# A change to a kernel

A Trainium2 kernel in Tile. Each change is traced through the code before it is run; then its result is given, and at the end why.

## The inputs

From the reference program:

~~~python
D_MODEL = 2048
BATCH = 1
SEQ = 256
DEPTH = 2
CHUNK = 128
EPS = 1e-6
D_FF = 4 * D_MODEL
N_RET_LAYERS = (DEPTH + 1) // 2
N_MLSTM_LAYERS = DEPTH // 2
RET_HEADS = D_MODEL // 256
RET_DK = D_MODEL // RET_HEADS
RET_QK = RET_HEADS * RET_DK
RET_V = 2 * D_MODEL
RET_DV = RET_V // RET_HEADS
RET_IN = 2 * RET_QK + 2 * RET_V
ROPE_BASE = 10000.0
ML_HEADS = 8
ML_QK = D_MODEL // 2
ML_DQK = ML_QK // ML_HEADS
ML_V = D_MODEL
ML_DV = ML_V // ML_HEADS
ML_IN = 2 * ML_QK + 2 * ML_V + 2 * ML_HEADS
GATE_SOFTCAP = 15.0
kernel_name = "hybrid_retention_mlstm_sqrelu_sandwich"
_drawn_inputs = setup_inputs
def setup_inputs(seed: int = 0) -> dict:
    key = jax.random.key(seed)
    ks = jax.random.split(key, 12)
    f32 = jnp.float32
    x = jax.random.normal(ks[0], (BATCH, SEQ, D_MODEL), f32)
    positions = jnp.broadcast_to(jnp.arange(SEQ, dtype=jnp.int32), (BATCH, SEQ))
    norm_g = 1.0 + 0.05 * jax.random.normal(ks[1], (DEPTH, 4, D_MODEL), f32)
    ret_w_in = jax.random.normal(ks[2], (N_RET_LAYERS, D_MODEL, RET_IN), f32) * D_MODEL ** -0.5
    ret_w_out = jax.random.normal(ks[3], (N_RET_LAYERS, RET_V, D_MODEL), f32) * RET_V ** -0.5
    mlstm_w_in = jax.random.normal(ks[4], (N_MLSTM_LAYERS, D_MODEL, ML_IN), f32) * D_MODEL ** -0.5
    i_bias = 0.1 * jax.random.normal(ks[5], (N_MLSTM_LAYERS, ML_HEADS), f32)
    f_bias = jnp.linspace(3.0, 6.0, ML_HEADS, dtype=f32)[None, :] \
        + 0.1 * jax.random.normal(ks[6], (N_MLSTM_LAYERS, ML_HEADS), f32)
    mlstm_b_gate = jnp.concatenate([i_bias, f_bias], axis=-1)
    mlstm_norm_g = 1.0 + 0.05 * jax.random.normal(ks[7], (N_MLSTM_LAYERS, ML_V), f32)
    mlstm_w_out = jax.random.normal(ks[8], (N_MLSTM_LAYERS, ML_V, D_MODEL), f32) * ML_V ** -0.5
    mlp_w1 = jax.random.normal(ks[9], (DEPTH, D_MODEL, D_FF), f32) * D_MODEL ** -0.5
    mlp_w2 = jax.random.normal(ks[10], (DEPTH, D_FF, D_MODEL), f32) * D_FF ** -0.5
    return {"x": x, "positions": positions, "norm_g": norm_g,
            "ret_w_in": ret_w_in, "ret_w_out": ret_w_out,
            "mlstm_w_in": mlstm_w_in, "mlstm_b_gate": mlstm_b_gate,
            "mlstm_norm_g": mlstm_norm_g, "mlstm_w_out": mlstm_w_out,
            "mlp_w1": mlp_w1, "mlp_w2": mlp_w2}
def setup_inputs(seed=0):
    import zlib
    import numpy as np
    out = dict(_drawn_inputs(seed))
    spreads = {}
    factors = {}
    for name, (base, spread) in spreads.items():
        noise = np.random.default_rng([zlib.crc32(name.encode()), seed]).standard_normal(out[name].shape)
        drawn = base * np.exp(spread * noise) if base else spread * noise
        out[name] = jnp.asarray(drawn.astype(out[name].dtype))
    for name, factor in factors.items():
        out[name] = (out[name] * factor).astype(out[name].dtype)
    return out
~~~

## The kernel

This version passes the check below. Parts that the changes do not touch are left out, as marked.

~~~python
from contextlib import ExitStack
import numpy as np
import concourse.bass as bass
import concourse.tile as tile
from concourse import mybir
from concourse.masks import make_identity
from concourse._compat import with_exitstack
F32 = mybir.dt.float32
F32R = mybir.dt.float32r
BF16 = mybir.dt.bfloat16
I32 = mybir.dt.int32
AF = mybir.ActivationFunctionType
ALU = mybir.AluOpType
AX = mybir.AxisListType
PSUM = bass.MemoryType.PSUM
P = 128
D = 2048
KT = D // P
S = 256
EPS = 1e-6
MAGIC = 12582912.0
TWO_PI = float(np.float32(2.0 * np.pi))
HALF = float(np.float32(0.49999997))
KA = 2
KB = 2 * KA
UN = 4 // KA
CE = KA * 512
KG = 4 * KA
SPLIT = 9
RAW = 4
# ... lines 31 to 34 left out
NV = 11
NG = 3
PACE = 1.5
X0 = 9
XN = 1
WARM = 14
EARLY = 4
RH, RV = 8, 4096
MV, MG = 2048, 6144
def inv_two_pi_parts(n):
    parts, rest = [], 0.15915494309189533576888376337251436
    for _ in range(n):
        m, e = np.frexp(rest)
        p = np.ldexp(np.floor(m * 4096.0), int(e) - 12)
        parts.append(float(np.float32(p)))
        rest -= p
    return parts
@with_exitstack
def trunk(ctx, tc, x, xt, positions, gcols, grows, w_rqk, w_rvg, w_ro, w_mqk, w_mvo, w_mg, b_gate,
          mg_cols, w_mo, w1a, w1b, w2, inv_freq, decay, out):
    nc = tc.nc
    const = ctx.enter_context(tc.tile_pool(name="const", bufs=1))
    wp = ctx.enter_context(tc.tile_pool(name="wp", bufs=SPLIT))
    work = ctx.enter_context(tc.tile_pool(name="work", bufs=1))
    small = ctx.enter_context(tc.tile_pool(name="small", bufs=3))
    dram = ctx.enter_context(tc.tile_pool(name="dram", bufs=1, space=bass.MemoryType.DRAM))
    psA = ctx.enter_context(tc.tile_pool(name="psA", bufs=4, space=PSUM))
    psB = ctx.enter_context(tc.tile_pool(name="psB", bufs=4, space=PSUM))
    gc_0 = const.tile([P, KT], F32, name="gc_0")
    nc.scalar.dma_start(out=gc_0, in_=gcols[:, 0:KT])
    gc_sb = const.tile([P, 2, 4, KT], F32, name="gc_sb")
    nc.gpsimd.dma_start(out=gc_sb.rearrange("p a b k -> p (a b k)"), in_=gcols)
    ident = const.tile([P, P], F32, name="ident")
    make_identity(nc, ident)
    neg_half = const.tile([P, 4], F32, name="neg_half")
    nc.gpsimd.memset(neg_half, -0.5)
    ones = const.tile([P, 2, 2, 2], F32, name="ones")
    nc.gpsimd.memset(ones, 1.0)
    x_sb = const.tile([P, 2, D], F32, name="x_sb")
    yacc = const.tile([P, 2, D], F32, name="yacc")
    hT_room = const.tile([P, 128 + KT * 2 * S], F32R, name="hT")
    hT = hT_room[:, 72:72 + KT * 2 * S].rearrange("p (k s) -> p k s", s=2 * S)
    rs = const.tile([P, 2, 2], F32, name="rs")
    rrow = const.tile([P, S], F32, name="rrow")
    xt_sb = [work.tile([P, KT // 2, S], F32, tag="zT", name="xt_sb", bufs=2) for _ in range(2)]
    def load_xt(k0, k1, queue):
        queue.dma_start(out=xt_sb[k0 // 8][:, k0 % 8:(k1 - 1) % 8 + 1, :], in_=xt[:, k0:k1, :])
    def load_x(t, nb):
        sl = slice(nb * 512, (nb + 1) * 512)
        nc.sync.dma_start(out=x_sb[:, t, sl], in_=x[t * P:(t + 1) * P, sl])
    mg_sb = const.tile([P, KT], F32, name="mg_sb")
    nc.gpsimd.dma_start(out=mg_sb, in_=mg_cols)
    bg_sb = const.tile([8, 2], F32, name="bg_sb")
# ... lines 88 to 91 left out
    def chunk(load):
        loads.append(load)
        return len(loads) - 1
    def step(fn, *ids):
        steps.append((ids, fn))
    now = [0]
    due = []
    def later(delay, fn):
        due.append((now[0] + delay, fn))
    def load_w(w):
        return lambda raw, queue: queue.dma_start(out=raw, in_=w)
    def mm_a(ps, xt, kt0, t, w, first, last, cols=slice(0, 512)):
        wh = w[0].rearrange("p (t c) -> p t c", c=512)
        wl = w[1].rearrange("p (t c) -> p t c", c=512)
        for i in range(KA):
            xh = xt[:, kt0 + i, t * P:(t + 1) * P]
            xl = xt[:, kt0 + i, S + t * P:S + (t + 1) * P]
            nc.tensor.matmul(ps, xh, wh[:, i, cols], start=first and i == 0, stop=False)
            nc.tensor.matmul(ps, xh, wl[:, i, cols], start=False, stop=False)
            nc.tensor.matmul(ps, xl, wh[:, i, cols], start=False, stop=last and i == KA - 1)
    def upper_b(ps, xt, kt0, wh, first, last):
        wh = wh.rearrange("p (t c) -> p t c", c=256)
        for i in range(KB):
            for j in range(2):
                nc.tensor.matmul(ps[j], wh[:, i, j * P:(j + 1) * P], xt[:, kt0 + i, :],
                                 start=first and i == 0, stop=last and i == KB - 1)
    def lower_b(ps, xt, kt0, wl):
        wl = wl.rearrange("p (t c) -> p t c", c=256)
        for i in range(KB):
            for j in range(2):
                nc.tensor.matmul(ps[j][:, 0:S], wl[:, i, j * P:(j + 1) * P], xt[:, kt0 + i, 0:S],
                                 start=False, stop=False)
    def halves(dst, ps):
        nc.scalar.copy(dst, ps[:, S:2 * S])
        nc.vector.tensor_tensor(dst, ps[:, 0:S], dst, op=ALU.add)
    def acc_tile():
        return psA.tile([P, 512], F32, tag="acc", name="acc")
    def block_a(w, evac, skew=False, before=None, tile=acc_tile):
        n = KT // KA
        ids = [chunk(load_w(w[c])) for c in range(n)]
        box = {}
        def part(t, c, ws):
            if c == 0:
                box[t] = tile()
            mm_a(box[t], hT, KA * c, t, ws[0], c == 0, c == n - 1)
        def opening(c, ws):
            wh, wl = (w.rearrange("p (t c) -> p t c", c=512) for w in ws[0])
            if c == 0:
                for t in range(2):
                    box[t] = tile()
            for low, w in ((0, wh), (S, wh), (0, wl)):
                for i in range(KA):
                    for t in range(2):
                        nc.tensor.matmul(box[t], hT[:, KA * c + i, low + t * P:low + (t + 1) * P], w[:, i],
                                         start=c + i + low == 0 and w is wh, stop=False)
        def upper(t, c, w):
            for i in range(KA):
                xh = hT[:, KA * c + i, t * P:(t + 1) * P]
                for low in range(2):
                    nc.tensor.matmul(box[t], xh, w[low][:, i * 512:(i + 1) * 512],
                                     start=c + i + low == 0, stop=False)
        def lower(t, c, w):
            for i in range(KA):
                nc.tensor.matmul(box[t], hT[:, KA * c + i, S + t * P:S + (t + 1) * P],
                                 w[0][:, i * 512:(i + 1) * 512], start=False, stop=False)
        if skew:
            for t in range(2):
                for c in range(n):
                    def go(ws, t=t, c=c):
                        if c == 0:
                            box[t] = tile()
                            upper(t, 0, ws[0])
                        elif c == 1:
                            upper(t, 1, ws[1])
                            lower(t, 0, ws[0])
                            lower(t, 1, ws[1])
                        else:
                            part(t, c, ws)
                        if c == n - 1:
                            evac(box[t], t)
                    step(go, *(ids[0:2] if c == 1 else [ids[c]]))
        else:
            for c in range(n):
                if before is not None:
                    step(lambda ws, c=c: before(c))
                def go(ws, c=c):
                    if c < EARLY and before is not None:
                        opening(c, ws)
                    else:
                        for t in range(2):
                            part(t, c, ws)
                    if c == n - 1:
                        for t in range(2):
                            evac(box[t], t)
                step(go, ids[c])
    def block_b(w, evac, between={}):
        n = KT // KB
        ids = [chunk(load_w(w[c])) for c in range(n)]
        box = []
        turns = (((0, 0),), ((0, 1), (1, 0)), ((1, 1), (1, 2), (1, 3)), ((0, 2), (0, 3)))
        for k, turn in enumerate(turns):
            used = sorted({c for _, c in turn})
            def go(ws, k=k, turn=turn, used=used):
                if not box:
                    box.extend([acc_tile(), acc_tile()])
                for low, c in turn:
                    w = ws[used.index(c)][low]
                    if low:
                        lower_b(box, hT, KB * c, w)
                    else:
                        upper_b(box, hT, KB * c, w, c == 0, c == n - 1)
                if k == len(turns) - 1:
                    evac(box)
            step(go, *[ids[c] for c in used])
            if k in between:
                step(lambda ws, f=between[k]: f())
    def out_slice(w, zt, first, between={}):
        for nb in range(4):
            box = {}
            for c in range(UN):
                i = chunk(load_w(w[nb, c]))
                def go(ws, nb=nb, c=c, box=box):
                    z = zt()
                    for t in range(2):
                        if c == 0:
                            box[t] = acc_tile()
                        mm_a(box[t], z, KA * c, t, ws[0], c == 0, c == UN - 1)
                    if c < UN - 1:
                        return
                    for t in range(2):
                        dst = yacc[:, t, nb * 512:(nb + 1) * 512]
                        if first:
                            nc.scalar.copy(dst, box[t])
                        else:
                            nc.vector.tensor_tensor(dst, box[t], dst, op=ALU.add)
                step(go, i)
                if UN * nb + c in between:
                    step(lambda ws, f=between[UN * nb + c]: f())
    def out_last(w, zt, layer, which, gcol, final):
        ids = [[chunk(load_w(w[nb, c])) for c in range(UN)] for nb in range(4)]
        state = {"ps": {}, "ss": {}}
        def finish(t, i, lo, hi):
            last = hi == D
            if last:
                pre = small.tile([P, 1], F32, tag="v", name="pre")
                nc.vector.tensor_reduce(pre, state["ss"][t][:, 0:i], axis=AX.X, op=ALU.add)
                nc.vector.tensor_scalar(pre, pre, 1.0 / D, EPS, op0=ALU.mult, op1=ALU.add)
            y = yacc[:, t, lo:hi]
            nc.vector.tensor_tensor(y, state["ps"][t][:, 0:hi - lo], y, op=ALU.add)
            g = state["rows"][lo // 1024][:, lo % 1024:(hi - 1) % 1024 + 1]
            ss = state["ss"][t][:, i:i + 1]
            if not last:
                later(1, lambda: (square_sum(y, ss),
                                  nc.gpsimd.tensor_tensor(y, y, g, op=ALU.mult)))
            else:
                square_sum(y, ss)
                m = small.tile([P, 1], F32, tag="m", name="m")
                nc.vector.scalar_tensor_tensor(m, ss, 1.0 / D, pre, op0=ALU.mult, op1=ALU.add)
                r = small.tile([P, 1], F32, tag="r", name="r")
                nc.gpsimd.tensor_tensor(r, m, neg_half[:, 0:1], op=ALU.pow)
                nc.vector.tensor_tensor(y, y, g, op=ALU.mult)
                residual(t, r, gcol, final)
        def piece(ts, i, lo, hi):
            nb, cols = lo // 512, slice(lo % 512, (hi - 1) % 512 + 1)
            for c in range(UN):
                def go(ws, c=c):
                    z = zt()
                    if lo == 0 and c == 0:
                        if 0 in ts:
                            load_rows(state, layer, which)
                        for t in ts:
                            state["ss"][t] = small.tile([P, 5], F32, tag="ss", name="ss")
                    for t in ts:
                        if c == 0:
                            state["ps"][t] = acc_tile()
                        mm_a(state["ps"][t][:, 0:hi - lo], z, KA * c, t, ws[0], c == 0, c == UN - 1, cols)
                    if c == UN - 1:
                        for t in ts:
                            finish(t, i, lo, hi)
# ... lines 271 to 278 left out
    def load_rows(state, layer, which):
        rows = []
        for i, tag in enumerate(("vh", "vb")):
            r = work.tile([P, 1032 if tag == "vh" else 1024], F32, tag=tag, name="rows")
            nc.gpsimd.dma_start(
                out=r[:, 0:1024],
                in_=grows[layer:layer + 1, which, i * 1024:(i + 1) * 1024].partition_broadcast(P))
            rows.append(r)
        state["rows"] = rows
    def split_scaled(src, r, h, l):
        nc.scalar.mul(h, src, r)
        nc.vector.scalar_tensor_tensor(l, src, r, h.bitcast(F32), op0=ALU.mult, op1=ALU.subtract)
    def weigh(ps, w, j):
        pt = work.tile([P, 384], F32, tag="rs", name="pt")
        nc.vector.tensor_tensor(pt, ps, w, op=ALU.mult)
        h = work.tile([P, 384], F32R, tag="s%d" % j, name="pth")
        l = work.tile([P, 384], F32R, tag="s%d" % (2 + j), name="ptl")
        nc.scalar.copy(h, pt)
        nc.vector.tensor_tensor(l, pt, h.bitcast(F32), op=ALU.subtract)
        return h, l
    def mm_pv(ps, pt, sl, vh, vl, first, last):
        nc.tensor.matmul(ps, pt[0][:, sl], vh, start=first, stop=False)
        nc.tensor.matmul(ps, pt[0][:, sl], vl, start=False, stop=False)
        nc.tensor.matmul(ps, pt[1][:, sl], vh, start=False, stop=last)
    def warm_up():
        a = small.tile([P, 1], F32, tag="v", name="warm")
        nc.vector.memset(a, 0.0)
        nc.scalar.mul(a, a, 1.0)
        b = work.tile([P, 512], BF16, tag="rc", name="idle")
        nc.vector.memset(b, 0.0)
        ps = psA.tile([P, 512], F32, tag="acc", name="idle_ps")
        for _ in range(WARM):
            nc.tensor.matmul(ps, b[:, 0:P], b, start=True, stop=True)
    def square_sum(src, acc):
        junk = work.tile([P, 512], BF16, tag="rc", name="junk")
        nc.scalar.activation(junk[:, 0:src.shape[-1]], src, AF.Square, accum_out=acc)
    def rstd_many(ss, n, k):
        m = small.tile([P, k], F32, tag="mm", name="mm")
        nc.vector.tensor_scalar(m, ss, 1.0 / n, EPS, op0=ALU.mult, op1=ALU.add)
        r = small.tile([P, k], F32, tag="rm", name="rm")
        nc.gpsimd.tensor_tensor(r, m, neg_half[:, 0:k], op=ALU.pow)
        return r
    def rstd_of(ss, n, parts=4, out=None):
        v = small.tile([P, 1], F32, tag="v", name="v")
        if parts > 1:
            nc.vector.tensor_reduce(v, ss, axis=AX.X, op=ALU.add)
            ss = v
        m = small.tile([P, 1], F32, tag="m", name="m")
        nc.vector.tensor_scalar(m, ss, 1.0 / n, EPS, op0=ALU.mult, op1=ALU.add)
        if out is None:
            out = small.tile([P, 1], F32, tag="r", name="r")
        nc.gpsimd.tensor_tensor(out, m, neg_half[:, 0:1], op=ALU.pow)
        return out
    def residual(t, r, gcol, final):
        def add(nb):
            sl = slice(nb * 512, (nb + 1) * 512)
            if final and t and nb == 0:
                nc.scalar.mul(yacc[:, t, sl], yacc[:, t, sl], r)
                nc.gpsimd.tensor_tensor(x_sb[:, t, sl], yacc[:, t, sl], x_sb[:, t, sl], op=ALU.add)
            else:
                nc.vector.scalar_tensor_tensor(x_sb[:, t, sl], yacc[:, t, sl], r, x_sb[:, t, sl],
                                               op0=ALU.mult, op1=ALU.add)
# ... lines 341 to 349 left out
        if not final:
            pre_norm(t, gcol, D1 if t else D0)
            if t == 0:
                held.update(range(now[0], now[0] + 5))
                slow.update(range(now[0] + 5, now[0] + 15))
    def pre_norm(t, gcol, delays):
        for nb in range(4):
            later(delays[nb], lambda nb=nb: turn_x(t, nb, gcol))
        later(delays[4], lambda: norm(t))
    def turn_x(t, nb, gcol):
        transpose_split(x_sb[:, t, nb * 512:(nb + 1) * 512], hT, 4 * nb, t, gcol)
    def norm(t):
        ss = small.tile([P, 4], F32, tag="ss2", name="ss2")
        for nb in range(4):
            later(nb, lambda nb=nb: square_sum(x_sb[:, t, nb * 512:(nb + 1) * 512], ss[:, nb:nb + 1]))
        def finish():
            rstd_of(ss, D, out=rs[:, t, 0:1])
            nc.gpsimd.tensor_scalar(rs[:, t, 1:2], rs[:, t, 0:1], 0.5, None, op0=ALU.mult)
        later(5, finish)
    def row_scale():
        ps = psB.tile([P, S], F32, tag="b", name="rr")
        for t in range(2):
            nc.tensor.matmul(ps[:, t * P:(t + 1) * P], rs[:, t, 0:1].broadcast_to([P, P]), ident,
                             start=True, stop=True)
        nc.scalar.copy(rrow, ps)
    def transpose_split(src, dst, kt0, t, gcol=None):
        ps = psB.tile([P, 4, P], F32, tag="b", name="tr")
        for i in range(4):
            nc.tensor.transpose(ps[:, i, :], src[:, i * P:(i + 1) * P], ident)
        hs = slice(t * P, (t + 1) * P)
        ls = slice(S + t * P, S + (t + 1) * P)
        if gcol is None:
            h = dst[:, kt0:kt0 + 4, hs]
            nc.scalar.copy(h, ps)
            nc.vector.tensor_tensor(dst[:, kt0:kt0 + 4, ls], ps, h.bitcast(F32), op=ALU.subtract)
        else:
            for i in range(4):
                nc.scalar.mul(dst[:, kt0 + i, hs], ps[:, i, :], gcol[:, kt0 + i:kt0 + i + 1])
            for i in range(4):
                h = dst[:, kt0 + i, hs]
                g = gcol[:, kt0 + i:kt0 + i + 1]
                nc.vector.scalar_tensor_tensor(dst[:, kt0 + i, ls], ps[:, i, :], g, h.bitcast(F32),
                                               op0=ALU.mult, op1=ALU.subtract)
    def z_tile():
        return work.tile([P, 4, 2 * S], F32R, tag="zT", name="zT", bufs=2)
    cos = const.tile([P, S], F32, name="cos")
    sin = const.tile([P, S], F32, name="sin")
    inv = small.tile([P, 1], F32, tag="inv", name="inv", bufs=1)
    nc.gpsimd.dma_start(out=inv, in_=inv_freq)
    pos_i = work.tile([P, S], I32, tag="z", name="pos_i", bufs=2)
    nc.gpsimd.dma_start(out=pos_i, in_=positions.partition_broadcast(P))
    def make_rotary():
        def tmp(nm):
            tag = {"ang": "s0", "al": "s2", "acc": "s3", "rnd": "q", "frac": "rs"}[nm]
            return work.tile([P, S], F32, tag=tag, name=nm)
        ang = tmp("ang")
        nc.vector.tensor_copy(ang, pos_i)
        nc.vector.tensor_scalar(ang, ang, inv, None, op0=ALU.mult)
        ahr = work.tile([P, S], F32R, tag="s1", name="ahr")
        nc.vector.tensor_copy(ahr, ang)
        ah = ahr.bitcast(F32)
        al = tmp("al")
        nc.vector.tensor_tensor(al, ang, ah, op=ALU.subtract)
        p = inv_two_pi_parts(5)
        acc = tmp("acc")
        rnd = tmp("rnd")
        nc.vector.tensor_scalar(acc, ah, p[4], None, op0=ALU.mult)
        for src, c in ((al, p[3]), (ah, p[3]), (al, p[2])):
            nc.vector.scalar_tensor_tensor(acc, src, c, acc, op0=ALU.mult, op1=ALU.add)
        frac = tmp("frac")
        def fold(src, c):
            nc.vector.tensor_scalar(rnd, src, c, MAGIC, op0=ALU.mult, op1=ALU.add)
            nc.vector.tensor_scalar(rnd, rnd, MAGIC, None, op0=ALU.subtract)
            nc.vector.scalar_tensor_tensor(frac, src, c, rnd, op0=ALU.mult, op1=ALU.subtract)
            nc.vector.tensor_tensor(acc, acc, frac, op=ALU.add)
        def angle(dst, shift):
            if shift:
                nc.vector.tensor_scalar(acc, acc, shift, None, op0=ALU.add)
            nc.vector.tensor_scalar(rnd, acc, MAGIC, None, op0=ALU.add)
            nc.vector.tensor_scalar(rnd, rnd, MAGIC, None, op0=ALU.subtract)
            nc.vector.tensor_tensor(frac, acc, rnd, op=ALU.subtract)
            nc.vector.tensor_scalar(frac, frac, HALF, -HALF, op0=ALU.min, op1=ALU.max)
            nc.scalar.activation(dst, frac, AF.Sin, scale=TWO_PI)
        for n, (src, c) in enumerate(((ah, p[2]), (al, p[1]), (ah, p[1]), (al, p[0]), (ah, p[0]))):
            later(2 + n, lambda src=src, c=c: fold(src, c))
        later(8, lambda: angle(sin, 0.0))
        later(9, lambda: angle(cos, 0.25))
        later(10, scale_rotary)
    def scale_rotary():
        row_scale()
        nc.vector.tensor_tensor(cos, cos, rrow, op=ALU.mult)
        nc.vector.tensor_tensor(sin, sin, rrow, op=ALU.mult)
    def spread(scores, values, turn, first, last):
        def go():
            values()
            later(4, lambda: turn(0))
            later(5 if last else 6, lambda: turn(1))
        return {0: scores, 2: go} if last else {2: scores, 5: go} if first else {1: scores, 3: go}
    def retention_phase(layer):
        live = [dict() for _ in range(RH)]
        def v_evac(h):
            def go(ps, t):
                if t == 0:
                    live[h]["vh"] = work.tile([P, 1032], F32R, tag="vh", name="vh")
                    live[h]["vl"] = work.tile([P, 1032], F32R, tag="vl", name="vl")
                sl = slice(t * 512, (t + 1) * 512)
                split_scaled(ps, rs[:, t, 0:1], live[h]["vh"][:, sl], live[h]["vl"][:, sl])
            return go
        def g_evac(h):
            def go(ps, t):
                if t == 0:
                    live[h]["g"] = work.tile([P, 1024], F32, tag="vb", name="g")
                nc.scalar.activation(live[h]["g"][:, t * 512:(t + 1) * 512], ps, AF.Silu,
                                     scale=rs[:, t, 0:1])
            return go
        def qk_evac(h, nm, scale):
            def go(ps):
                a = work.tile([P, 2, S], F32, tag="rc", name="rc")
                b = work.tile([P, 2, S], F32, tag="rs", name="rs")
                r = work.tile([P, 2, S], F32, tag=nm, name=nm)
                for j in range(2):
                    halves(r[:, j], ps[j])
                    for dst, f in ((a, cos), (b, sin)):
                        if scale == 1.0:
                            nc.vector.tensor_tensor(dst[:, j], r[:, j], f, op=ALU.mult)
                        else:
                            nc.vector.scalar_tensor_tensor(dst[:, j], r[:, j], scale, f,
                                                           op0=ALU.mult, op1=ALU.mult)
                nc.gpsimd.tensor_tensor(r[:, 0, :], a[:, 0, :], b[:, 1, :], op=ALU.subtract)
                nc.gpsimd.tensor_tensor(r[:, 1, :], a[:, 1, :], b[:, 0, :], op=ALU.add)
                live[h][nm] = r
                if nm == "q":
                    dc = work.tile([P, 384], F32, tag="w", name="dc", bufs=2)
                    nc.gpsimd.dma_start(out=dc, in_=decay[h])
                    live[h]["dc"] = dc
            return go
        def attn(h, last=False):
            L = live[h]
            def scores():
                ps = psB.tile([P, 384], F32, tag="b", name="sc")
                for m, n0, n1, c0 in ((0, 0, 256, 0), (1, 128, 256, 256)):
                    for d in range(2):
                        nc.tensor.matmul(ps[:, c0:c0 + n1 - n0], L["k"][:, d, m * P:(m + 1) * P],
                                         L["q"][:, d, n0:n1], start=d == 0, stop=d == 1)
                L["pt"] = weigh(ps, L["dc"], h % 2)
            def values():
                mv = small.tile([P, 2, 2], F32, tag="mv", name="mv")
                pv = []
                for t in range(2):
                    ps = psB.tile([P, 512], F32, tag="b", name="pv")
                    pairs = ((0, 0),) if t == 0 else ((128, 0), (256, 1))
                    for i, (c, m) in enumerate(pairs):
                        sl = slice(m * 512, (m + 1) * 512)
                        mm_pv(ps, L["pt"], slice(c, c + P), L["vh"][:, sl], L["vl"][:, sl],
                              i == 0, i == len(pairs) - 1)
                    pv.append(ps)
                for t in range(2):
                    st = small.tile([P, 6], F32, tag="st", name="st")
                    nc.vector.bn_stats(st, pv[t])
                    nc.vector.bn_aggr(mv[:, t, :], st)
                r = rstd_many(mv[:, :, 1], 1.0, 2)
                def scale():
                    L["z"] = []
                    for t in range(2):
                        z = work.tile([P, 512], F32, tag="z", name="z", bufs=2)
                        nc.vector.tensor_scalar(z, pv[t], mv[:, t, 0:1], r[:, t:t + 1],
                                                op0=ALU.subtract, op1=ALU.mult)
                        nc.vector.tensor_tensor(z, z, L["g"][:, t * 512:(t + 1) * 512], op=ALU.mult)
                        L["z"].append(z)
                later(1, scale)
            def turn(t):
                if t == 0:
                    L["zT"] = z_tile()
                transpose_split(L["z"][t], L["zT"], 0, t)
            return spread(scores, values, turn, h == 0, last)
        def in_v(h):
            block_a(w_rvg[h], v_evac(h))
        def in_g(h):
            block_a(w_rvg[RH + h], g_evac(h))
        def in_qk(h, between={}):
            block_b(w_rqk[h], qk_evac(h, "q", 1.0), between)
            block_b(w_rqk[RH + h], qk_evac(h, "k", 0.0625), {k - 4: f for k, f in between.items()})
        v_evac0, g_evac0 = v_evac(0), g_evac(0)
        def start(c):
            for low in range(2):
                for kt in (2 * c, 2 * c + 1):
                    src = xt_sb[kt // 8][:, kt % 8, :]
                    g = gc_0[:, kt:kt + 1]
                    if low:
                        nc.vector.scalar_tensor_tensor(hT[:, kt, S:2 * S], src, g, hT[:, kt, 0:S].bitcast(F32),
                                                       op0=ALU.mult, op1=ALU.subtract)
                    elif c < EARLY:
                        nc.vector.tensor_scalar(hT[:, kt, 0:S], src, g, None, op0=ALU.mult)
                    else:
                        nc.scalar.mul(hT[:, kt, 0:S], src, g)
            if c == 0:
                later(N0, lambda: norm(0))
                later(N1, lambda: norm(1))
        block_a(w_rvg[0], lambda ps, t: later(NV, lambda: v_evac0(ps, t)), before=start,
                tile=lambda: psB.tile([P, 512], F32, tag="b", name="acc0"))
        step(lambda ws: make_rotary())
        block_a(w_rvg[RH], lambda ps, t: later(NG, lambda: g_evac0(ps, t)))
        in_qk(0)
        for h in range(1, RH):
# ... lines 554 to 561 left out
    def mlstm_phase(layer):
        G = 4
# ... lines 564 to 569 left out
                def go(ws, c=c):
                    if c == 0:
                        box.append(acc_tile())
                    wh = ws[0][0].rearrange("p (t c) -> p t c", c=P)
                    for i in range(KG):
                        nc.tensor.matmul(box[0], wh[:, i], hT[:, KG * c + i, :], start=c + i == 0,
                                         stop=c == n - 1 and i == KG - 1)
                    if c == n - 1:
                        gate_math(box[0])
# ... lines 579 to 583 left out
        def gate_math(ps):
            tags = {"e": "s0", "u": "s1", "d": "s2", "ln": "s3", "ig": "rc", "fg": "rs", "M": "s1",
                    "bc": "s2", "a": "s0", "mo": "s3", "ab": "rs"}
            def t8(nm):
                return work.tile([P, S], F32, tag=tags[nm], name=nm)[0:8]
            one8 = work.tile([P, P], F32, tag="z", name="one8", bufs=2)[0:8]
            nc.gpsimd.memset(one8, 1.0)
            b15 = small.tile([8, 2], F32, tag="b15", name="b15", bufs=1)
            nc.vector.tensor_scalar(b15, bg_sb, 1.0 / 15.0, None, op0=ALU.mult)
            ig, fg = t8("ig"), t8("fg")
            raw = work.tile([P, S], F32, tag="s0", name="graw")
            low = work.tile([P, S], F32, tag="s1", name="glow")
# ... lines 596 to 623 left out
            mn = small.tile([8, 1], F32, tag="mn", name="mn", bufs=1)
# ... lines 625 to 628 left out
            Md = dram.tile([8, S], F32, name="Md")
            nc.gpsimd.dma_start(out=Md, in_=M)
            gt.update(a=a, ab=ab, Md=Md, mo=mo)
        def gate_cols():
            ps = psB.tile([P, 5, 8], F32, tag="b", name="gc")
            for i, src in enumerate((gt["a"][:, 0:P], gt["a"][:, P:S], gt["ab"],
                                     gt["mo"][:, 0:P], gt["mo"][:, P:S])):
                nc.tensor.transpose(ps[:, i, :], src, ident[0:8, 0:8])
            ac = const.tile([P, 3, 8], F32, name="ac")
            en = const.tile([P, 2, 8], F32, name="en")
            nc.vector.tensor_copy(ac, ps[:, 0:3, :])
            nc.scalar.activation(en, ps[:, 3:5, :], AF.Exp, scale=-1.0)
            gt.update(ac=ac, en=en)
            live[0]["load_m"]()
        def v_evac(g):
            def go(ps, t):
                if t == 0:
                    for nm, one in (("vh", 1.0), ("vl", 0.0)):
                        v = work.tile([P, 1032], F32R, tag=nm, name=nm)
                        live[g][nm] = v.rearrange("p (t h c) -> p t h c", t=2, h=2)
                        nc.gpsimd.tensor_scalar(live[g][nm][:, :, :, 256:258], ones, one, None,
                                                op0=ALU.mult)
                split_scaled(ps.rearrange("p (h c) -> p h c", h=2), rs[:, t, 0:1],
                             live[g]["vh"][:, t, :, 0:256], live[g]["vl"][:, t, :, 0:256])
            return go
        def o_evac(g):
            def go(ps, t):
                if t == 0:
                    live[g]["o"] = work.tile([P, 1024], F32, tag="vb", name="o")
                o = live[g]["o"][:, t * 512:(t + 1) * 512]
                nc.scalar.activation(o, ps, AF.Tanh, scale=rs[:, t, 1:2])
                nc.gpsimd.tensor_scalar(o, o, 0.5, 0.5, op0=ALU.mult, op1=ALU.add)
            return go
        def qk_evac(g, nm, scale):
            def go(ps):
                r = work.tile([P, 2, S], F32, tag=nm, name=nm)
                for j in range(2):
                    halves(r[:, j], ps[j])
                    if scale is None:
                        nc.vector.tensor_tensor(r[:, j], r[:, j], rrow, op=ALU.mult)
                    else:
                        nc.vector.scalar_tensor_tensor(r[:, j], r[:, j], scale, rrow,
                                                       op0=ALU.mult, op1=ALU.mult)
                live[g][nm] = r
            return go
        def attn(g):
            L = live[g]
            def load_m():
                L["w"] = []
                for j in range(2):
                    h = 2 * g + j
                    w = work.tile([P, 384], F32, tag="w", name="w", bufs=2)
                    m = gt["Md"][h:h + 1, :]
                    nc.gpsimd.dma_start(out=w[:, 0:S], in_=m.partition_broadcast(P))
                    nc.gpsimd.dma_start(out=w[:, S:384], in_=m[:, P:S].partition_broadcast(P))
                    L["w"].append(w)
            def weights():
                for j in range(2):
                    h = 2 * g + j
                    w = L["w"][j]
                    for i, c0 in enumerate((0, 256, 128)):
                        nc.scalar.activation(w[:, c0:c0 + P], w[:, c0:c0 + P], AF.Exp,
                                             bias=gt["ac"][:, i, h:h + 1], scale=-1.0)
                        if i < 2:
                            nc.gpsimd.affine_select(w[:, c0:c0 + P], w[:, c0:c0 + P], pattern=[[1, P]],
                                                    compare_op=ALU.is_ge, fill=0.0, base=0,
                                                    channel_multiplier=-1)
            def scores():
                weights()
                L["pt"] = []
                for j in range(2):
                    ps = psB.tile([P, 384], F32, tag="b", name="sc")
                    for m, n0, n1, c0 in ((0, 0, 256, 0), (1, 128, 256, 256)):
                        nc.tensor.matmul(ps[:, c0:c0 + n1 - n0], L["k"][:, j, m * P:(m + 1) * P],
                                         L["q"][:, j, n0:n1], start=True, stop=True)
                    L["pt"].append(weigh(ps, L["w"][j], j))
            def values():
                pv = []
                for t in range(2):
                    for j in range(2):
                        ps = psB.tile([P, 512], F32, tag="b", name="pv")
                        pairs = ((0, 0),) if t == 0 else ((128, 0), (256, 1))
                        for i, (c, m) in enumerate(pairs):
                            mm_pv(ps[:, 0:258], L["pt"][j], slice(c, c + P), L["vh"][:, m, j, :],
                                  L["vl"][:, m, j, :], i == 0, i == len(pairs) - 1)
                        pv.append(ps)
                d = small.tile([P, 4], F32, tag="d", name="d")
                for i, ps in enumerate(pv):
                    t, h = i // 2, 2 * g + i % 2
                    di = d[:, i:i + 1]
                    nc.vector.tensor_scalar(di, ps[:, 256:257], -1.0, gt["en"][:, t, h:h + 1],
                                            op0=ALU.mult, op1=ALU.max)
                    nc.vector.tensor_tensor(di, ps[:, 256:257], di, op=ALU.max)
                nc.vector.reciprocal(d, d)
                ss = small.tile([P, 4], F32, tag="ssh", name="ssh")
                for i, ps in enumerate(pv):
                    junk = work.tile([P, 512], BF16, tag="rc", name="junk")
                    nc.scalar.activation(junk[:, 0:256], ps[:, 0:256], AF.Square, scale=d[:, i:i + 1],
                                         accum_out=ss[:, i:i + 1])
                def scale():
                    r = rstd_many(ss, 256.0, 4)
                    nc.gpsimd.tensor_tensor(r, r, d, op=ALU.mult)
                    def finish():
                        L["z"] = []
                        for t in range(2):
                            z = work.tile([P, 512], F32, tag="z", name="z", bufs=2)
                            for j in range(2):
                                i = 2 * t + j
                                o = L["o"][:, t * 512 + j * 256:t * 512 + (j + 1) * 256]
                                nc.vector.scalar_tensor_tensor(z[:, j * 256:(j + 1) * 256],
                                                               pv[i][:, 0:256], r[:, i:i + 1], o,
                                                               op0=ALU.mult, op1=ALU.mult)
                            L["z"].append(z)
                    later(1, finish)
                later(1, scale)
            def turn(t):
                if t == 0:
                    L["zT"] = z_tile()
                transpose_split(L["z"][t], L["zT"], 0, t, mg_sb[:, 4 * g:4 * g + 4])
            def values_next():
                values()
                if g + 1 < G:
                    live[g + 1]["load_m"]()
            L["load_m"] = load_m
            return spread(scores, values_next, turn, g == 0, g == G - 1)
        def in_v(g, skew=False):
            block_a(w_mvo[g], v_evac(g), skew)
        def in_o(g):
            block_a(w_mvo[4 + g], o_evac(g))
        def in_qk(g, between={}):
            block_b(w_mqk[g], qk_evac(g, "q", None), between)
            block_b(w_mqk[4 + g], qk_evac(g, "k", float(np.float32(128.0 ** -0.5))),
                    {k - 4: f for k, f in between.items()})
        parts = [attn(g) for g in range(G)]
        in_v(0, skew=True)
        gates()
# ... lines 765 to 767 left out
        for g in range(1, G):
            in_qk(g, parts[g - 1])
            in_v(g)
            in_o(g)
            if g < G - 1:
                out_slice(w_mo[g - 1], lambda g=g: live[g - 1]["zT"], g == 1)
        out_slice(w_mo[G - 2], lambda: live[G - 2]["zT"], False, parts[G - 1])
        out_last(w_mo[G - 1], lambda: live[G - 1]["zT"], layer, 1,
                 gc_sb[:, layer, 2, :], False)
    def mlp_phase(layer, final):
        NS = 16
        a, b = w1b[layer], w2[layer]
        mids = [None] * NS
        first = {}
        def evac_rows(ps, t):
            r = work.tile([P, 512], F32, tag="z", name="r", bufs=2)
            nc.scalar.activation(r, ps, AF.Relu, scale=rs[:, t, 0:1])
            nc.vector.tensor_tensor(r, r, r, op=ALU.mult)
            first[t] = r
        def turn():
            mids[0] = z_tile()
            for t in range(2):
                transpose_split(first[t], mids[0], 0, t)
        def evac_cols(s, half):
            def go(ps):
                if half == 0:
                    mids[s] = z_tile()
                r = work.tile([P, 2, S], F32, tag="rc", name="r")
                for j in range(2):
                    halves(r[:, j], ps[j])
                    nc.vector.scalar_tensor_tensor(r[:, j], r[:, j], 0.0, rrow, op0=ALU.max, op1=ALU.mult)
                r2 = work.tile([P, 2, S], F32, tag="rs", name="r2")
                nc.gpsimd.tensor_tensor(r2, r, r, op=ALU.mult)
                h = mids[s][:, 2 * half:2 * half + 2, 0:S]
                nc.scalar.square(h, r)
                nc.vector.tensor_tensor(mids[s][:, 2 * half:2 * half + 2, S:2 * S], r2, h.bitcast(F32),
                                        op=ALU.subtract)
            return go
        def in_slice(s, between={}):
            for half in range(2):
                block_b(a[2 * (s - 1) + half], evac_cols(s, half),
                        {k - 4 * half: f for k, f in between.items()})
        block_a(w1a[layer], evac_rows, skew=True)
        in_slice(1, {1: row_scale, 3: turn})
        for s in range(2, NS):
            out_slice(b[s - 2], lambda s=s: mids[s - 2], s == 2)
            in_slice(s)
        out_slice(b[NS - 2], lambda: mids[NS - 2], False)
        nxt = None if final else gc_sb[:, layer + 1, 0, :]
        out_last(b[NS - 1], lambda: mids[NS - 1], layer, 3, nxt, final)
    retention_phase(0)
    mlp_phase(0, False)
    mlstm_phase(1)
    mlp_phase(1, True)
    def pace(n):
        return n // 2 + (n > 0) if n < 16 else int(8 + (n - 15) * PACE)
    last_use = {}
    for n, (ids, _) in enumerate(steps):
# ... lines 826 to 830 left out
    def load_to(end, queue=nc.sync):
        for i in range(loaded[0], min(end, len(loads))):
            before = {1: (2, 4), 2: (4, 6), 3: (6, 8), 4: (8, 12), 6: (12, 16)}
            if i in before and i < 4:
                load_xt(*before[i], nc.sync if i == 1 else queue)
            for k in range(XN * (i - X0), XN * (i - X0 + 1)):
                if 0 <= k < 8:
                    load_x(k // 4, k % 4)
            tiles[i] = wp.tile([P, CE], F32, tag="raw", name="raw", bufs=RAW)
            if i == 0:
                nc.sync.dma_start(out=tiles[i][:, 0:512], in_=w_rvg[0, 0, :, 0:512])
                load_xt(0, 2, nc.scalar)
                nc.sync.dma_start(out=tiles[i][:, 512:CE], in_=w_rvg[0, 0, :, 512:CE])
            else:
                loads[i](tiles[i], queue)
# ... lines 846 to 852 left out
    for n, (ids, fn) in enumerate(steps):
# ... lines 854 to 858 left out
        def split_next(now):
# ... lines 860 to 863 left out
            wh = wp.tile([P, CE], F32R, tag="wh", name="wh")
# ... lines 865 to 869 left out
            wl = wh if packed else wp.tile([P, CE], F32R, tag="wl", name="wl")
            tiles[split] = (wh, wl)
            def low_packed():
                h, r = (t.rearrange("p (t c) -> p t c", c=P) for t in (wh, raw))
                nc.vector.tensor_tensor(h[:, :, 64:104], r[:, :, 0:40], h[:, :, 0:40].bitcast(F32),
                                        op=ALU.subtract)
            def low(early=split < EARLY):
                h = wh.bitcast(F32)
                for part in (slice(0, 512), slice(512, CE)) if early else (slice(0, CE),):
                    nc.vector.tensor_tensor(wl[:, part], raw[:, part], h[:, part], op=ALU.subtract)
# ... lines 880 to 886 left out
        def split_to(end, now):
            nonlocal many
            while split < min(gone + SPLIT, pace(n), end) and (many > 0 or split <= soon):
                many -= 1
                split_next(now)
# ... lines 892 to 897 left out
def retention_decay():
    f = np.float32
    lg = np.log1p(-np.power(2.0, -5.0 - np.arange(RH))).astype(f)
    m = np.arange(P)[:, None]
    n = np.arange(S)[None, :]
    rel = (n - m)
    full = np.exp((np.maximum(rel, 0).astype(f)[None] * lg[:, None, None]).astype(np.float64))
    full = np.where(rel >= 0, full, 0.0).astype(f)
    return np.ascontiguousarray(np.concatenate([full, full[:, :, 0:P]], axis=2))
def columns_a(w):
    k, n = w.shape
    return np.ascontiguousarray(w.reshape(k // (KA * P), KA, P, n // 512, 512).transpose(3, 0, 2, 1, 4)).reshape(
        n // 512, k // (KA * P), P, CE)
def columns_b(w):
    k, n = w.shape
    return np.ascontiguousarray(w.reshape(k // (KB * P), KB, P, n // 256, 256).transpose(3, 0, 2, 1, 4)).reshape(
        n // 256, k // (KB * P), P, CE)
def rows_a(w):
    k, n = w.shape
    return np.ascontiguousarray(w.reshape(k // 512, UN, KA, P, n // 512, 512).transpose(0, 4, 1, 3, 2, 5)).reshape(
        k // 512, n // 512, UN, P, CE)
def gate_columns(w):
    out = np.zeros((KT // KG, P, KG, P), w.dtype)
    rows = w.reshape(KT // KG, KG, P, 16).transpose(0, 2, 1, 3)
    out[..., 0:8], out[..., 32:40] = rows[..., 0:8], rows[..., 8:16]
    return out.reshape(KT // KG, P, CE)
def kernel(**inputs):
# ... lines 925 to 952 left out
    args = [nc.dram_tensor(k, v.shape, mybir.dt.from_np(v.dtype), kind="ExternalInput").ap()
            for k, v in arrays.items()]
    out = nc.dram_tensor("out", (S, D), F32, kind="ExternalOutput").ap()
# ... lines 956 to 960 left out
~~~

## The check

Each version is built for the chip and then run in the instruction-level simulator with its race detector on. The run must end, and the outputs must be finite and agree with the reference within bounds. A version can fail by a data race, a semaphore race, a deadlock, NaN or inf, wrong values, a read of memory that it has not written, or a refusal by the build. The simulator fills memory that was never written with NaN and refuses most reads of bytes that still belong to an earlier tile. Tile gives a tile its slot at its first write; tiles of one tag take their slots in the order in which the code first writes them, while other ready work may be reordered; a deadlock over slots is found when the kernel is built. The race detector takes semaphore waits and drains, with what follows from them, as order. Queue order serves between TensorE's matmuls and transposes, except in the row-tile case below; on another engine it does not order a compute instruction's write after an earlier compute instruction's read, whatever the distance. It also counts as data races, when nothing orders them, two engines on one PSUM bank and 32-partition quadrant, reads included; two matmuls from different row tiles of one tiling mode into one bank and quadrant; and two Pool instructions in which different Q7 cores both read or both write the same 16 partitions, the cores being counted from each operand's start partition. A wait on an engine's compute instruction covers its earlier compute instructions. Most reads of SBUF or PSUM bytes last written under another tensor's name are refused, padding included.

## Change 1, to the kernel above

~~~diff
--- before.py
+++ after.py
@@ -390,6 +390,35 @@
                 g = gcol[:, kt0 + i:kt0 + i + 1]
                 nc.vector.scalar_tensor_tensor(dst[:, kt0 + i, ls], ps[:, i, :], g, h.bitcast(F32),
                                                op0=ALU.mult, op1=ALU.subtract)
+    def turn_blocks(src, dst, kt0, t, gcol=None):
+        b = work.tile([P, 512], F32, tag="z", name="zb", bufs=2)
+        nc.vector.transpose(b.rearrange("p (m k c) -> p k m c", m=4, c=32),
+                            src.rearrange("p (k m c) -> p k m c", m=4, c=32))
+        def away():
+            d = dram.tile([P, 512], F32, tag="zd", name="zd", bufs=2)
+            nc.sync.dma_start(out=d, in_=b)
+            later(2, lambda: back(d.rearrange("(i a) (m f) -> m a i f", i=4, m=4)))
+        def back(d):
+            q = work.tile([P, 512], F32, tag="z", name="zq", bufs=2)
+            for m in range(4):
+                nc.sync.dma_start(out=q[32 * m:32 * m + 32].rearrange("a (i f) -> a i f", i=4), in_=d[m])
+            later(2, lambda: parts(q.rearrange("p (i k c) -> p k i c", k=4, c=32)))
+        def parts(q):
+            def part(k, lo):
+                return dst[:, k, lo + t * P:lo + t * P + P].rearrange("p (i c) -> p i c", c=32)
+            for i in range(4):
+                if gcol is None:
+                    nc.scalar.copy(part(kt0 + i, 0), q[:, i])
+                else:
+                    nc.scalar.mul(part(kt0 + i, 0), q[:, i], gcol[:, i:i + 1])
+            for i in range(4):
+                h = part(kt0 + i, 0).bitcast(F32)
+                if gcol is None:
+                    nc.vector.tensor_tensor(part(kt0 + i, S), q[:, i], h, op=ALU.subtract)
+                else:
+                    nc.vector.scalar_tensor_tensor(part(kt0 + i, S), q[:, i], gcol[:, i:i + 1], h,
+                                                   op0=ALU.mult, op1=ALU.subtract)
+        later(1, away)
     def z_tile():
         return work.tile([P, 4, 2 * S], F32R, tag="zT", name="zT", bufs=2)
     cos = const.tile([P, S], F32, name="cos")
@@ -443,7 +472,7 @@
         def go():
             values()
             later(4, lambda: turn(0))
-            later(5 if last else 6, lambda: turn(1))
+            later(5 if last else 8, lambda: turn(1))
         return {0: scores, 2: go} if last else {2: scores, 5: go} if first else {1: scores, 3: go}
     def retention_phase(layer):
         live = [dict() for _ in range(RH)]
@@ -514,13 +543,14 @@
                         z = work.tile([P, 512], F32, tag="z", name="z", bufs=2)
                         nc.vector.tensor_scalar(z, pv[t], mv[:, t, 0:1], r[:, t:t + 1],
                                                 op0=ALU.subtract, op1=ALU.mult)
-                        nc.vector.tensor_tensor(z, z, L["g"][:, t * 512:(t + 1) * 512], op=ALU.mult)
-                        L["z"].append(z)
+                        g = L["g"][:, t * 512:(t + 1) * 512]
+                        nc.vector.tensor_tensor(g, z, g, op=ALU.mult)
+                        L["z"].append(g)
                 later(1, scale)
             def turn(t):
                 if t == 0:
                     L["zT"] = z_tile()
-                transpose_split(L["z"][t], L["zT"], 0, t)
+                (transpose_split if last else turn_blocks)(L["z"][t], L["zT"], 0, t)
             return spread(scores, values, turn, h == 0, last)
         def in_v(h):
             block_a(w_rvg[h], v_evac(h))
@@ -731,20 +761,19 @@
                     def finish():
                         L["z"] = []
                         for t in range(2):
-                            z = work.tile([P, 512], F32, tag="z", name="z", bufs=2)
                             for j in range(2):
                                 i = 2 * t + j
                                 o = L["o"][:, t * 512 + j * 256:t * 512 + (j + 1) * 256]
-                                nc.vector.scalar_tensor_tensor(z[:, j * 256:(j + 1) * 256],
-                                                               pv[i][:, 0:256], r[:, i:i + 1], o,
+                                nc.vector.scalar_tensor_tensor(o, pv[i][:, 0:256], r[:, i:i + 1], o,
                                                                op0=ALU.mult, op1=ALU.mult)
-                            L["z"].append(z)
+                            L["z"].append(L["o"][:, t * 512:(t + 1) * 512])
                     later(1, finish)
                 later(1, scale)
             def turn(t):
                 if t == 0:
                     L["zT"] = z_tile()
-                transpose_split(L["z"][t], L["zT"], 0, t, mg_sb[:, 4 * g:4 * g + 4])
+                (transpose_split if g == G - 1 else turn_blocks)(L["z"][t], L["zT"], 0, t,
+                                                                 mg_sb[:, 4 * g:4 * g + 4])
             def values_next():
                 values()
                 if g + 1 < G:
@@ -780,14 +809,14 @@
         mids = [None] * NS
         first = {}
         def evac_rows(ps, t):
-            r = work.tile([P, 512], F32, tag="z", name="r", bufs=2)
+            r = work.tile([P, 512], F32, tag="qk"[t], name="r")
             nc.scalar.activation(r, ps, AF.Relu, scale=rs[:, t, 0:1])
             nc.vector.tensor_tensor(r, r, r, op=ALU.mult)
             first[t] = r
-        def turn():
-            mids[0] = z_tile()
-            for t in range(2):
-                transpose_split(first[t], mids[0], 0, t)
+        def turn(t):
+            if t == 0:
+                mids[0] = z_tile()
+            turn_blocks(first[t], mids[0], 0, t)
         def evac_cols(s, half):
             def go(ps):
                 if half == 0:
@@ -808,7 +837,7 @@
                 block_b(a[2 * (s - 1) + half], evac_cols(s, half),
                         {k - 4 * half: f for k, f in between.items()})
         block_a(w1a[layer], evac_rows, skew=True)
-        in_slice(1, {1: row_scale, 3: turn})
+        in_slice(1, {1: row_scale, 3: lambda: turn(0), 7: lambda: turn(1)})
         for s in range(2, NS):
             out_slice(b[s - 2], lambda s=s: mids[s - 2], s == 2)
             in_slice(s)
~~~

### Trace

1. The diff, hunk by hunk.
   - A new `turn_blocks(src, dst, kt0, t, gcol)`: tile `zb` (tag "z", 2 slots), a DRAM tile `zd` (`bufs=2`), tile `zq` (tag "z"), writes into `dst` at columns `lo + t*P`, spread over `later` calls.
   - `spread`: the second turn moves from delay 6 to 8 when not last.
   - Retention `scale`: the product is written into `g` (tag "vb") instead of `z`.
   - Retention `turn`: `turn_blocks` except for the last head.
   - mLSTM `finish`: the result goes into `o` (tag "vb") in place, with no `z` tile.
   - mLSTM `turn`: `turn_blocks` except for g = 3, with four gain columns.
   - MLP `evac_rows`: `r` moves from tag "z" to "q" (t=0) and "k" (t=1). `turn` now takes t and calls `turn_blocks`.
   - `in_slice(1, ...)`: keys 1, 3 and 7 instead of 1 and 3.

2. Does the index algebra of `turn_blocks` give a transpose? VectorE transposes 32x32 blocks, as the Trainium skill says on its transpose paths. Block (k, m) of `src` goes to place (m, k) of `b`: b[32i+a, m, k, c] = src[32i+c, 128k+32m+a]. The view `"(i a) (m f) -> m a i f"` gives d[m][a, i, (k c)] = b[32i+a, m, k, c]. `back` puts that at q[32m+a, i, k, c]. `parts` views q as p k i c and writes dst[32m+a, k, 32i+c] = src[32i+c, 128k+32m+a]. Row 32m+a of tile k and column 32i+c are the full transpose. Values are right.

3. Are the operands legal? The transpose operands start at partition 0 and have three free dims, both in SBUF. The DMA destinations `q[32 * m:32 * m + 32]` step partitions in dim 0 only, and DRAM carries the blocking. The ScalarE and VectorE operands are [P, 4, 32] in SBUF. `h` is a bitcast of equal width. Gain columns `gcol[:, i:i+1]` with kt0 = 0 match `transpose_split`'s `kt0 + i`. The skill does not say how the builder treats a multi-dim operand of a transpose; nothing printed makes it wrong.

4. DRAM ordering: `d` is written by `nc.sync.dma_start(out=d, in_=b)` and read by four DMAs on the same queue. The skill on DMA says a queue gives no order between them. `zd` is a Tile DRAM tile, read through views of it, so Tile places the completion wait; `Md` takes the same path through tile accesses. The read is ordered by that wait.

5. Slots of tag "z" for a middle retention head, with go at step 0: `z` for t=0 and t=1 at +1, last read by the products into `g`; `zb` at +4, out to DRAM at +5; `zq` at +7, read by `parts` at +9; second `zb` at +8, out at +9; second `zq` at +11, read at +13. At +8 the live tile is only the first `zq`, so the second `zb` takes the freed slot. At +11 the first `zq` has had its readers emitted. No first write waits on an instruction emitted behind it, and no cycle forms.

6. Is the longer chain in time for its consumer? In the printed mLSTM loop, go follows turn 3 of the first `block_b` of `in_qk(g)`. Then come 4 more steps, 8 of `in_v` and 8 of `in_o`, so `out_slice` begins about +21, after +13. For g = 0, go follows key 5, leaving 2 + 16 steps before `out_slice` at about +19. That closes. Retention's loop (554 to 561) is left out, so its corresponding count cannot be taken.

7. Is "vb" overwritten early? In mLSTM, `o_evac(g)` for the next head first writes "vb" at about +20, after the second block transpose at +8. For the last head, go comes after step 2 of the slice; five slice steps remain, the turns are at +4 and +5, and `load_rows` in `out_last` is at +6. The code order is transpose first, then rows. Tile waits accordingly.

8. In-place `o`: in0 is PSUM, in1 and out are the same SBUF elements, same order and step. One tensor input is from PSUM, which VectorE allows. `g = z * g` is likewise exact-overlap elementwise. Fine.

9. MLP `evac_rows`: `"qk"[t]` is "q" or "k", tiles of [P, 512] F32, as large as the [P, 2, S] tiles. The q and k readers are score matmuls of the previous phase, emitted before. No SBUF growth.

10. MLP `turn` timing. `in_slice` hands each half `{k - 4 * half: f}`. Half 0 has keys 1, 3, 7; its `block_b` has k = 0..3, so `row_scale` follows k=1 and `turn(0)` follows k=3. Half 1 has keys -3, -1, 3, so `turn(1)` follows its k=3, the last thing of `in_slice(1)`. Call the step of `turn(0)` M. Half 1 takes M+1 to M+4, and `turn(1)` is M+5.

11. `turn(0)`: `zb` at M, `away` at M+1, `back` at M+3, `parts` at M+5. That first write of `mids[0]` covers columns 0:128 and 256:384 (t = 0).

12. `turn(1)`: `zb` at M+5, `away` at M+6, `back` at M+8, `parts` at M+10. Columns 128:256 and 384:512 of `mids[0]` are first written there.

13. Who reads `mids[0]`, and when? The loop `for s in range(2, NS): out_slice(b[s - 2], lambda s=s: mids[s - 2], s == 2)` starts directly after `in_slice(1)`. Its first step is M+6: `z = zt()` is `mids[0]`, and `for t in range(2)` calls `mm_a(box[t], z, KA * c, t, ...)`. For t = 1 this reads `xt[:, kt0 + i, P:2P]` and `xt[:, kt0 + i, S + P:S + 2P]`, with kt0 = 0, then 2 at M+7, 0 at M+8, 2 at M+9. All are emitted before `parts` of t = 1.

14. Could `later` run sooner than counted? The loop that drains `due` is left out. But `later` appends `now[0] + delay`, and the three delays 1, 2, 2 are nested, so the chain cannot finish within the step that begins it. Delay use elsewhere fits steps: last-head turns at +4 and +5 feed an `out_last` at +6. A unit making five of these delays elapse before the very next step has no support in the printed code.

15. What does the early read meet? Tile orders by emission, so a read emitted before the write gets no wait on it; the later write instead waits on the read. `mids[0]` has its slot from the t = 0 parts. Its t = 1 columns still hold bytes of whichever zT tile used that slot in the retention phase. The check refuses most reads of bytes last written under another tensor's name. Values would be wrong too, but the refusal comes at the read.

16. Remaining places: slot order of "zT" is `mids[1]` (written in `evac_cols(1, 0)` just before M), then `mids[0]`; two slots suffice, so no deadlock precedes the run. `zb` at M+5 takes the slot freed by the first `zb`.

17. Weighing: steps 2 to 9 close, subject to the left-out retention loop. Step 13 is certain by emission order and falls in `mlp_phase(0, False)`, on the first matmuls of its first out slice for t = 1. The forecast is a refused read of another tile's bytes.

Verdict before the run: it reads memory that it has not written, or goes out of bounds (chance of passing: 4 in 100).

### Result

The version read memory that it had not written, or went out of bounds.

~~~text
RuntimeError: Attempt to read data for sbuf tensor zT_6696 (id: 1108) accessed memory that's potentially conflicting with
  - zT_6040 (line 423, id: 1006)
~~~

## Trying a fix

Step 13 found it: `zT_6696` is likely `mids[0]`, whose t = 1 columns still hold `zT_6040`, likely the last head's tile; both come from `z_tile`, line 423. Step 12's `parts` must be emitted before M+6, so both turns must start earlier, with `row_scale` still before k=3.

~~~diff
--- before.py
+++ after.py
@@ -838,5 +838,5 @@
                         {k - 4 * half: f for k, f in between.items()})
         block_a(w1a[layer], evac_rows, skew=True)
-        in_slice(1, {1: row_scale, 3: lambda: turn(0), 7: lambda: turn(1)})
+        in_slice(1, {0: lambda: turn(0), 1: lambda: turn(1), 2: row_scale})
         for s in range(2, NS):
             out_slice(b[s - 2], lambda s=s: mids[s - 2], s == 2)
~~~

Counting from k=0 of half 0 as H, the turns fall at H+1 and H+3, their `parts` at H+6 and H+8, and the first out slice at H+11. `row_scale` at H+5 precedes the first `rrow` reader at H+6. Tag "z" starts zb, zb, zq, zq, and each zq finds a zb already sent out, so two slots serve. The step count is unchanged. Left-out scheduling and values in later phases, which the refusal hid, remain the risk. Chance of passing: 85 in 100.

The patched version passed the check.

The pass confirms that the new order closes the fault and hides no second one in the simulator; it was not run on a chip. The patch cures the fault: the write now precedes the reads. It gives up only spacing, the turns being two steps apart, not five. Only the `parts` of `turn(1)` came late: with `turn(0)` at M, its `parts` at M+5 preceded M+6. `turn(0)` moves as well because it makes the `mids[0]` that `turn(1)` passes on, so `turn(1)` cannot come before it. With both turns in step M the out slice would begin at M+5, the step of both `parts`; whether that is in time rests on the left-out lines that drain `due`.

## Why change 1 failed

The rule is in the check's text: most reads of SBUF or PSUM bytes last written under another tensor's name are refused, and the matmul's read here was. Tile orders by emission, so a read emitted first gets no wait on the later write. Before the change, `turn` called `transpose_split` for both halves at M, and the first out slice began at M+5, after both writes.

On a chip the matmuls would multiply stale activations, so the values would be wrong there too (not run).

The trace in hindsight. Step 13, with the count of step 12, decided it. Step 14 rested on left-out lines that drain `due`; both runs agree with its reading of delays as steps. The patched version keeps `turn_blocks` in the retention, mLSTM and MLP phases and passes, which settles for this check the doubts of steps 3 and 6, the left-out retention loop included, and agrees with the wait that step 4 expects. The trace named no second fault, and the run showed none.

To carry over. When a direct write becomes a chain of deferred steps, count from the last trigger to the first consumer step for every half of the tile. Under Tile, a read emitted before its write gets no wait on it.
